# A change to a kernel

A Trainium2 kernel in Tile. Each change is traced through the code before it is run; then its result is given, and at the end why.

## The inputs

From the reference program:

~~~python
D_MODEL = 1024
BATCH = 1
SEQ = 1024
DEPTH = 2
GRID_W = 64
CTX_LEN = 256
HEAD_DIM = 64
N_Q_HEADS = 8
N_KV_HEADS = 2
Q_PER_KV = N_Q_HEADS // N_KV_HEADS
ATTN_WIDTH = N_Q_HEADS * HEAD_DIM
KV_WIDTH = N_KV_HEADS * HEAD_DIM
N_FOURIER_GROUPS = 8
FOURIER_GROUP_DIM = 64
FOURIER_WIDTH = N_FOURIER_GROUPS * FOURIER_GROUP_DIM
MIX_WIDTH = ATTN_WIDTH + FOURIER_WIDTH
IN_WIDTH = ATTN_WIDTH + 2 * KV_WIDTH + FOURIER_WIDTH
WINDOW = 128
BLOCK = 128
FFN_HIDDEN = -(-8 * D_MODEL // (3 * 256)) * 256
ROPE_THETA = 10000.0
ROPE_PAIRS_PER_AXIS = HEAD_DIM // 4
RMS_EPS = 1e-6
N_MOD = 6
NEG_INF = -1e30
kernel_name = 'hybrid_fourier_windowed_gqa_dit_block'
_drawn_inputs = setup_inputs
def setup_inputs(seed: int = 0) -> dict:
    key = jax.random.key(seed)
    ks = jax.random.split(key, 17)
    f32 = jnp.float32
    D = D_MODEL
    def nrm(k, shape, s):
        return jax.random.normal(k, shape, f32) * s
    return {
        'x': nrm(ks[0], (BATCH, SEQ, D), 1.0),
        'c': nrm(ks[1], (BATCH, D), 1.0),
        'ctx': nrm(ks[2], (BATCH, CTX_LEN, D), 1.0),
        'c_ctx': nrm(ks[3], (D,), 1.0),
        'w_ada': nrm(ks[4], (DEPTH, D, N_MOD * D), 0.5 * D ** -0.5),
        'b_ada': nrm(ks[5], (DEPTH, N_MOD * D), 0.02),
        'norm_pre_mix': 1.0 + nrm(ks[6], (DEPTH, D), 0.05),
        'norm_post_mix': 1.0 + nrm(ks[7], (DEPTH, D), 0.05),
        'norm_pre_ffn': 1.0 + nrm(ks[8], (DEPTH, D), 0.05),
        'norm_post_ffn': 1.0 + nrm(ks[9], (DEPTH, D), 0.05),
        'w_in': nrm(ks[10], (DEPTH, D, IN_WIDTH), D ** -0.5),
        'w_out': nrm(ks[11], (DEPTH, MIX_WIDTH, D), MIX_WIDTH ** -0.5),
        'w_fourier': nrm(ks[12], (DEPTH, N_FOURIER_GROUPS, FOURIER_GROUP_DIM, FOURIER_GROUP_DIM), FOURIER_GROUP_DIM ** -0.5),
        'sink': nrm(ks[13], (DEPTH, N_Q_HEADS), 0.5),
        'w_gate': nrm(ks[14], (DEPTH, D, FFN_HIDDEN), D ** -0.5),
        'w_up': nrm(ks[15], (DEPTH, D, FFN_HIDDEN), D ** -0.5),
        'w_down': nrm(ks[16], (DEPTH, FFN_HIDDEN, D), FFN_HIDDEN ** -0.5),
    }
def setup_inputs(seed=0):
    import zlib
    import numpy as np
    out = dict(_drawn_inputs(seed))
    spreads = {}
    factors = {'norm_pre_mix': 2.73, 'norm_post_mix': 2.752, 'norm_post_ffn': 2.807, 'sink': 64.0}
    for name, (base, spread) in spreads.items():
        noise = np.random.default_rng([zlib.crc32(name.encode()), seed]).standard_normal(out[name].shape)
        drawn = base * np.exp(spread * noise) if base else spread * noise
        out[name] = __import__('jax').numpy.asarray(drawn.astype(out[name].dtype))
    for name, factor in factors.items():
        out[name] = (out[name] * factor).astype(out[name].dtype)
    return out
~~~

## The kernel

This version passes the check below. Parts that the changes do not touch are left out, as marked.

~~~python
from itertools import chain
import numpy as np
import concourse.bacc as bacc
import concourse.bass as bass
import concourse.tile as tile
from concourse import mybir
from concourse.bass_utils import run_bass_kernel_spmd
F32 = mybir.dt.float32
F32R = mybir.dt.float32r
BF16 = mybir.dt.bfloat16
F16 = mybir.dt.float16
I32 = mybir.dt.int32
# ... lines 13 to 15 left out
L = 2
P = 128
D = 1024
KD = D // P
S = 1024
C = 256
T = C + S
BW = 640
HD = 64
NB = S // P
# ... lines 26 to 36 stand in the diff
def constants():
    f32 = np.float32
    c = np.zeros((P, NCONST), f32)
    c[:, ID0:ID0 + P] = np.eye(P, dtype=f32)
    c[:, ON0:ON0 + P] = 1.0
# ... lines 42 to 55 left out
    row = (pos // 64).astype(f32)
# ... lines 57 to 79 left out
def layout(inputs):
# ... lines 81 to 88 left out
    o["wada"] = w.transpose(0, 3, 1, 5, 6, 4, 2).reshape(L, 3, 2, KD, P, 1024)
    o["cvec"] = np.stack([a["c"][0], a["c_ctx"]]).reshape(2, 2, 4, P).transpose(1, 0, 2, 3).reshape(16, P)
    b = a["b_ada"].reshape(L, 3, 2, KD, P)
    o["bada"] = b.transpose(4, 0, 1, 3, 2).reshape(P, L, 48)
    g = np.stack([a[n] for n in ("norm_pre_mix", "norm_post_mix", "norm_pre_ffn", "norm_post_ffn")], axis=1)
    o["gain"] = g.reshape(L, 4, KD, P).transpose(3, 0, 1, 2)
    w = a["w_in"].reshape(L, KD, P, 10, P)
    w = w[:, :, :, [4, 5, 0, 1, 2, 3, 6, 7, 8, 9], :]
# ... lines 97 to 104 stand in the diff
        s = slice(HD * b, HD * b + HD)
        w[:, s, :, s] = f[:, :, b].transpose(0, 2, 1, 3)
    o["wfour"] = w
    o["sink"] = np.broadcast_to(a["sink"][None], (P, L, 8))
    return o
def mix(*parts):
    live = [[g, 0, n] for g, n in parts]
    while live:
        p = min(live, key=lambda e: e[1] / e[2])
        c = next(p[0], StopIteration)
        if c is StopIteration:
            live.remove(p)
        else:
            p[1] += 1 if c is None else c
def run(*gens):
    for g in gens:
        for _ in g:
            pass
def steps(gen, n):
    for _ in range(n):
        next(gen, None)
def part(gen, n):
    for _ in range(n):
        if next(gen, StopIteration) is StopIteration:
            return
        yield
# ... lines 131 to 133 left out
def cost(m, k, w):
    return m * k * 3 * w / 2400
# ... lines 136 to 143 left out
        for blk in range(1 if ctx else (C + P * self.k1 - 1) // BW + 1):
# ... lines 145 to 152 left out
        s = net.sc.tile([P, 1024], F32, tag="sc", name="score")
# ... lines 154 to 169 left out
        hs = slice(h, h + 1)
# ... lines 171 to 173 left out
        with net.tc.high_priority(offset=AHEAD_OF):
# ... lines 175 to 178 left out
        tp = net.ps.tile([P, 512], F32, tag="ps", name="tp")
# ... lines 180 to 184 left out
        parts = 1 if net.whole else 2
        pt = [net.PT[(net.npt + e) % len(net.PT)][:, 0:256 * n] for e in range(parts)]
        net.npt += parts
        with net.tc.high_priority(offset=AHEAD_OF):
# ... lines 189 to 198 left out
            self.pv = net.ps.tile([P, 384], F32, tag="ps", name="pv")
# ... lines 200 to 220 left out
class Net:
    def __init__(self, tc, pools, io):
        self.tc, self.nc, self.io = tc, tc.nc, io
        nc = self.nc
        (one, self.raw, self.w, self.tmp, self.rp, self.qsp, self.sm, self.sc, self.ps, *self.ar) = pools
        self.X = one.tile([P, KD, T], F32, name="X")
        self.arena = [None, None]
        self.new_arena(0)
        self.A = one.tile([P, 8 * BW + 4], F32, name="A")
# ... lines 230 to 239 left out
        self.Y = self.A[:, 0:8 * BW].rearrange("p (k n) -> p k n", k=KD)
        self.cst = one.tile([P, NCONST - 2 * P], F32, name="cst")
        self.bf = one.tile([P, 3 * P], BF16, name="bf")
        self.half = one.tile([P, KD, 2, 2], F32, name="half")
# ... lines 244 to 246 left out
        self.gain = one.tile([P, L, 4, KD], F32, name="gain")
        self.bf1 = one.tile([P, P], BF16, name="bf1")
        self.sink = one.tile([P, L, 8], BF16, name="sink")
        self.mhalf = one.tile([P, 8], F32, name="mhalf")
        self.mod = [one.tile([P, 3, KD, 2, 2], F32, name=f"mod{l}") for l in range(L)]
        self.scl = [one.tile([P, 4, KD, 2], F32, name=f"scl{l}") for l in range(L)]
        self.fsc = [one.tile([P, 2, KD, 2], F32, name=f"fsc{l}") for l in range(L)]
        self.fpow = [one.tile([P, 2, 1], I32, name=f"fpow{l}") for l in range(L)]
# ... lines 255 to 270 stand in the diff
        nc.sync.dma_start(self.bada[:], io["bada"])
        sink = self.tmp.tile([P, L, 8], F32, tag="t", name="sink0")
        nc.sync.dma_start(sink[:], io["sink"])
        msk = self.tmp.tile([P, 2 * P], F32, tag="t", name="msk")
        nc.sync.dma_start(msk[:], io["const"][:, ML0:NCONST])
        self.ident = self.cst[:, ID0:ID0 + P]
# ... lines 277 to 287 left out
        for i in range(3):
            row = slice(32 * i, 32 * i + 1)
            nc.vector.tensor_copy(self.sink[row], sink[row])
            if i < 2:
                nxt = slice(32 * i + 32, 32 * i + 33)
                part = self.tmp.tile([P, L, 8], BF16, tag="t", name="part")
# ... lines 294 to 309 left out
    def halves(self, i, shape, types, name):
        return [self.ar[i].tile(shape, t, tag=f"half{n}", name=f"{name}{n}") for n, t in enumerate(types)]
    def new_arena(self, i, second=F32R):
        self.arena[i] = self.halves(i, [P, 8 * BW], (F32R, second), f"arena{i}")
        return self.arena[i]
    def both(self, arena, c0=0, c1=BW):
        at = lambda k, i: BW * (2 * (k % 4) + i)
# ... lines 317 to 330 left out
            t = self.ps.tile([P, 512], F32, tag="ps", name="accn")
            yield a, a + h, t[:, 0:h], [(t[:, 0:h], 0, h)]
    def psum(self, w):
        t = self.sc.tile([P, 1024], F32, tag="sc", name="acc")
        if w > 512:
            h = w // 2
            return t[:, 512 - h:512 + h], [(t[:, 512 - h:512], 0, h), (t[:, 512:512 + h], h, w)]
        return t[:, 0:w], [(t[:, 0:w], 0, w)]
    def weight(self, src, w=1024):
        nc = self.nc
        raw = self.raw.tile([P, 1024], F32, tag="raw", name="raw")
        self.loaded = nc.sync.dma_start(raw[:, 0:w], src)
        hi = self.w.tile([P, 1024], F32R, tag="w", name="hi")
        lo = self.w.tile([P, 1024], F32R, tag="w", name="lo")
# ... lines 345 to 348 left out
        nc, one, n = self.nc, float(1 << 23), bits.shape[1]
# ... lines 350 to 357 left out
        ps = self.ps.tile([P, 2 * NP], F32, tag="ps", name="wsum")[:, 0:b - a]
# ... lines 359 to 362 left out
    def norms(self, l):
        for i in range(2 * AHEAD):
            self.start(l, i)
            yield
        self.factor(l, 0, 2 * AHEAD)
# ... lines 368 to 370 left out
    def load(self, l, i):
        raw = [self.raw.tile([P, 1024], F32, tag="raw", name="raw") for _ in range(2)]
        for j in range(2):
            self.loaded = self.nc.sync.dma_start(raw[j][:], self.io[("wgate", "wup")[i % 2]][l, i // 2 + NP * j])
        return raw
    def start(self, l, i):
        raw = self.load(l, i)
# ... lines 378 to 382 left out
    def copy(self, l, i, j, n):
        return self.wc[l, i // 2, i % 2, j].rearrange("p (e n) -> p e n", e=2)[:, :, 0:n]
    def sums(self, l, i, raw, out, keep):
        nc = self.nc
        s = self.sp[l][:, 0, i:i + 1].bitcast(F32)
        made = []
# ... lines 389 to 393 left out
        def parts(j, src):
            hi, lo = out(j)
            nc.scalar.activation(hi, src, AF.Copy, scale=s)
            nc.vector.scalar_tensor_tensor(lo, src, s, hi, op0=ALU.mult, op1=ALU.subtract)
            if keep:
                nc.scalar.dma_start(self.copy(l, i, j, self.WIDE[j])[:, 0], hi)
                made.append((j, lo))
        q = slice(0, 512), slice(512, 1024)
        a11, a12, a21, a22 = raw[0][:, q[0]], raw[0][:, q[1]], raw[1][:, q[0]], raw[1][:, q[1]]
        parts(0, raw[0][:])
# ... lines 404 to 413 stand in the diff
        parts(3, raw[1][:])
        yield
        store()
    def ahead(self, l):
        def out(j):
            t = self.w.tile([P, 2, 1024], F16, tag="w", name="wa")
            return [t[:, e, 0:self.WIDE[j]] for e in range(2)]
        for i in range(2 * AHEAD):
            yield from self.sums(l, i, self.load(l, i), out, True)
    def wino(self, l, i, raw=None):
        tiles = [self.w.tile([P, 2048], F16, tag="w", name="ww") for _ in range(4)]
# ... lines 425 to 448 left out
    def ada(self, l, units, ahead, spare, rest=0.5):
        nc = self.nc
        todo = [(u, q) for u in units for q in range(4)]
        raws, spare = [], list(spare)
        def load():
            if todo:
                u, q = todo.pop(0)
                if spare:
                    raw = spare.pop(0)
                else:
                    raw = self.raw.tile([P, 1024], F32, tag="raw", name="wada")[:].rearrange("p (k n) -> p k n", k=2)
                self.loaded = nc.sync.dma_start(raw, self.io["wada0"][u, q].rearrange("p (k n) -> p k n", k=2))
                raws.append(raw)
        def finish(u, t):
            p2 = self.ps.tile([P, 8], F32, tag="ps", name="ada2")
# ... lines 464 to 478 left out
            ps = self.ps.tile([P, 512], F32, tag="ps", name="ada")
# ... lines 480 to 514 left out
        ps = self.ps.tile([P, P], F32, tag="ps", name="fps")
        nc.tensor.matmul(ps[0:1, :], col, self.ident, start=True, stop=True)
        nc.vector.tensor_reduce(m[0:1, :], ps[0:1, :], axis=AX.X, op=ALU.max)
        ps = self.ps.tile([P, 8], F32, tag="ps", name="fps")
# ... lines 519 to 523 left out
        scl, sh = self.scl[l][:, 2, :, 0:nj], self.mod[l][:, 1, :, 1, 0:nj]
# ... lines 525 to 529 left out
        ps = self.highest(m[:, 2:3])
# ... lines 531 to 533 left out
        for i, src in enumerate((scl, sh)):
            nc.vector.tensor_scalar(self.fsc[l][:, i, :, 0:nj], src, a, None, op0=ALU.mult)
    def modulation(self, l, parts):
        nc, part = self.nc, self.half
# ... lines 538 to 557 left out
    def stats(self, src, w, key):
        nc = self.nc
        s = self.rp.tile([P, BW], F32, tag="r", name="ssq")
        for k in range(KD):
            if k == 0:
                nc.scalar.activation(s[:, 0:w], src(k), AF.Square)
            else:
                t = self.tmp.tile([P, BW], F32, tag="t", name="sq")
                nc.scalar.activation(t[:, 0:w], src(k), AF.Square)
                nc.vector.tensor_tensor(s[:, 0:w], s[:, 0:w], t[:, 0:w], op=ALU.add)
            if k % 2:
                yield
        n = w // P
        ps = self.ps.tile([P, 8], F32, tag="ps", name="nps")
        for t in range(n):
            nc.tensor.matmul(ps[:, t:t + 1], s[:, P * t:P * t + P], self.ones[:, 0:1], start=True, stop=True)
        m = self.sm.tile([P, 8], F32, tag="nm", name="nm")
        r = self.sm.tile([P, 8], F32, tag="nr", name="nr")
        e = self.sm.tile([P, 8], F32, tag="ne", name="ne")
        m, r, e = m[:, 0:n], r[:, 0:n], e[:, 0:n]
        with self.tc.high_priority(offset=1000):
            nc.vector.tensor_scalar(m, ps[:, 0:n], 1.0 / D, EPS, op0=ALU.mult, op1=ALU.add)
            nc.gpsimd.tensor_tensor(r, m, self.mhalf[:, 0:n], op=ALU.pow)
            nc.vector.tensor_tensor(e, r, r, op=ALU.mult)
            nc.vector.tensor_tensor(e, e, m, op=ALU.mult)
            nc.vector.tensor_scalar(e, e, -0.5, 1.5, op0=ALU.mult, op1=ALU.add)
            nc.vector.tensor_tensor(r, r, e, op=ALU.mult)
        self.rs[key] = r
        yield
# ... lines 587 to 607 stand in the diff
        for s0, s1, j in self.segs(a, b):
            c = slice(s0 - a, s1 - a)
            self.nc.vector.scalar_tensor_tensor(out[:, c], src[:, c], scl[:, k, j:j + 1], r[:, c],
                                                op0=ALU.mult, op1=ALU.mult)
    def shifted(self, l, a, b, k, t, arena):
        hh, hl = self.both(arena)(k)
        for s0, s1, j in self.segs(a, b):
            c = slice(s0 - a, s1 - a)
            sh = self.mod[l][:, 0, k, 0, j:j + 1]
# ... lines 617 to 625 stand in the diff
        scl, sh = self.fsc[l][:, 0], self.fsc[l][:, 1]
        r = self.spread(key, w)
        yield
        def parts(k, c, src):
            n = src.shape[1] // h
            src = src.rearrange("p (c n) -> p c n", c=n)
            hi, lo = (G[k // 2][:, k % 2, e, c:c + n, 0:h] for e in range(2))
            nc.scalar.copy(hi, src)
            nc.vector.tensor_tensor(lo, src, hi, op=ALU.subtract)
        for k in range(KD // 2):
# ... lines 636 to 643 left out
            one, two = u
# ... lines 645 to 647 left out
            nc.vector.tensor_tensor(one[:, 0:h], one[:, h:w], one[:, 0:h], op=ALU.subtract)
            nc.vector.tensor_tensor(one[:, h:w], two[:, h:w], one[:, h:w], op=ALU.subtract)
            parts(k, 3, one)
            nc.vector.tensor_tensor(two[:, h:w], two[:, h:w], one[:, 0:h], op=ALU.subtract)
            nc.vector.tensor_tensor(two[:, 0:h], two[:, 0:h], two[:, h:w], op=ALU.subtract)
            parts(k, 5, two)
            yield
    def postnorm(self, l, which, a, b, done=None, share=False, y=None):
# ... lines 656 to 675 stand in the diff
        for mt in order:
            a = C if (l == 1 and blk == 0 and mt >= 2) else b0
            w = b1 - a
            wt = self.weight(self.io["win"][l, mt])
            for r0, r1, ps, parts in self.regions(w, narrow and mt != 1):
                yield from self.gemm([(parts, wt)], self.both(self.H, a - b0 + r0), KD)
                self.evac(mt, ps, a + r0, a + r1)
            self.ready.add((l, blk, mt))
# ... lines 684 to 690 left out
    def evac(self, mt, ps, a, b):
        nc = self.nc
        w = b - a
        if mt == 0:
            kr = self.tmp.tile([P, BW], F32, tag="t", name="kr")
            self.rope(kr, ps, a, b)
            for g in range(2):
                sl = slice(HD * g, HD * g + HD)
                hi, lo = self.KHI[g], self.KLO[g]
# ... lines 700 to 709 left out
                p2 = self.ps.tile([P, 512], F32, tag="ps", name="vps")
# ... lines 711 to 738 left out
        blk = q0 // BW
# ... lines 740 to 781 left out
        self.nc.vector.tensor_tensor(lo, src, hi.bitcast(F32), op=ALU.subtract)
    def fourier(self, l):
        nc, X, H = self.nc, self.X, self.both(self.H, 0, 512)
        assert all((l, b, m) in self.ready for b in range(2) for m in range(6, 10))
# ... lines 786 to 808 left out
        now = fold(0)
        for i, c0 in ((0, CC0), (1, SS0)):
            ps = self.ps.tile([P, 512], F32, tag="ps", name="abps")
# ... lines 812 to 819 left out
                ps = self.ps.tile([P, 512], F32, tag="ps", name="v12")
# ... lines 821 to 825 left out
        wp = self.ps.tile([P, 8], F32, tag="ps", name="wps")
# ... lines 827 to 832 left out
                ps = self.ps.tile([P, 512], F32, tag="ps", name="pq")
# ... lines 834 to 866 left out
            ps = self.ps.tile([P, 512], F32, tag="ps", name="vc")
# ... lines 868 to 878 left out
            po = self.ps.tile([P, C], F32, tag="ps", name="fc")
# ... lines 880 to 889 left out
    def outproj(self, l, a, b, narrow=False):
# ... lines 891 to 894 left out
        for k in range(KD):
            self.split(*self.both(self.H, 0, w)(k), self.X[:, k, a:b])
        yield 0.1
        for m in range(KD):
            wt = self.weight(self.io["wout"][l, m])
# ... lines 900 to 909 stand in the diff
        def begin():
            if fresh:
                i = fresh.pop(0)
                raws[i] = self.start(l, i)
        def ready(m):
            i = 2 * m[1] + m[2]
            if m[1] >= AHEAD and i not in both:
# ... lines 917 to 919 left out
        def matrix(blk, f, kind):
# ... lines 921 to 924 left out
            g, to = self.GT[j], self.GT[2 * kind + j]
            one = self.ps.tile([P, 512], F32, tag="ps", name="p1")[:, 0:h]
            rest = self.sc.tile([P, 1024], F32, tag="sc", name="p2")
            two, three = rest[:, 0:h], rest[:, 512:512 + h]
            def product(ps, a, c, start):
                w, o = ops[a]
                for k in range(KD // 2):
                    for t, (e, x) in enumerate(((0, 0), (1, 0), (0, 1))):
                        at = 1024 * e + o + P * k
                        nc.tensor.matmul(ps, w[:, at:at + P], G[k // 2][:, k % 2, x, c, 0:h], start=(start and k + t == 0),
                                         stop=(k == KD // 2 - 1 and t == 2), skip_group_check=True)
            C21, C22, C11, C12 = (to[:, q, 0:h] for q in range(4))
# ... lines 937 to 953 left out
            if kind == 0:
                nc.scalar.activation(to[:, 1:4, 0:h], to[:, 1:4, 0:h], AF.Silu, scale=inv)
            else:
                nc.vector.scalar_tensor_tensor(to[:, 1:4, 0:h], to[:, 1:4, 0:h], inv, g[:, 1:4, 0:h],
                                               op0=ALU.mult, op1=ALU.mult)
            yield
            product(one, 3, 5, False)
            if kind == 0:
                nc.scalar.activation(C21, one, AF.Silu, scale=inv)
# ... lines 963 to 968 stand in the diff
            e = self.he[:, blk, f:f + 1]
# ... lines 970 to 988 stand in the diff
        for m, after in zip(seq + [None], seq[1:] + [None, None]):
            if m == (1, AHEAD - 1, 0):
                begin()
            now = matrix(*m) if m else iter(())
            for n, who in enumerate((now, now, before, now, before, now, now)):
                if who is not None and next(who, 0) is None:
# ... lines 995 to 1010 stand in the diff
        self.nc.vector.tensor_reduce(self.dmax[:], ss[:], axis=AX.X, op=ALU.max)
    def down_scale(self, blk):
# ... lines 1013 to 1019 stand in the diff
            nc.vector.scalar_tensor_tensor(m[:, 1:2], m[:, 0:1], m[:, 0:1], self.dmax[:], op0=ALU.mult, op1=ALU.mult)
            nc.vector.tensor_scalar(sq[:], m[:, 1:2], 1e-30, None, op0=ALU.max)
            ps = self.ps.tile([P, 8], F32, tag="ps", name="dsum")[:, 0:1]
# ... lines 1023 to 1076 stand in the diff
    def program(self):
        nc = self.nc
        A, B = (0, BW), (BW, T)
        for k in range(KD):
            nc.sync.dma_start(self.X[:, k, 0:BW], self.io["xin"][:, k, 0:BW])
        spare = [self.X[:, 2 * i:2 * i + 2, BW:BW + 512] for i in range(4)]
        spare += [self.A[:, 1024 * i:1024 * i + 1024].rearrange("p (k n) -> p k n", k=2) for i in range(5)]
        early = self.ada(0, range(4), (4, 12), spare)
        next(early)
# ... lines 1086 to 1092 stand in the diff
        for u in range(4):
            steps(early, 6)
            steps(pre, 2)
            steps(ops, 2)
        with self.tc.issue_after(self.loaded.ins):
            self.rope_tables()
            for k in range(KD):
                nc.sync.dma_start(self.X[:, k, BW:T], self.io["xin"][:, k, BW:T])
        work = self.ada(0, range(4, 12), (), [], 1.7)
        first, side = iter(()), self.xstats(*B, "B")
        for l in range(L):
            last = l == L - 1
            self.turn_to(l)
            if l == 0:
                steps(side, 4)
                run(self.inproj0(tiles, weights, out))
# ... lines 1109 to 1115 stand in the diff
                mix((self.inproj(l, 0, (1, 0, 2, 3, 4, 5)), cost(6, KD, BW - C)), (side, 8))
            blocks = [A, B] if l == 0 else [(C, C + 512), (C + 512, T)]
            w = blocks[0][1] - blocks[0][0]
            queries = [(False, n) for n in range(NB)]
            if l == 0:
                queries = [(True, 0), (True, 1)] + queries
            fill = chain(self.inproj(l, 0, (6, 7, 8, 9) if l == 0 else (9,)), self.operands(l, *B),
                         self.inproj(l, 1, range(10), True), self.fourier(l), self.outproj(l, *blocks[0], True))
            early = chain(self.norms(l), self.ahead(l)) if l == 0 else iter(())
            mix((fill, FILL[l]), (self.attn(l, queries), ATT[l]), (work, 20), (early, 8 * AHEAD))
# ... lines 1126 to 1138 stand in the diff
                         self.prenorm(l, *blocks[0], "A", self.G[0]))
            mix((self.outproj(l, *blocks[1]), cost(KD, KD, w)), (side, 29))
            self.G[1] = operands(l % 2)
            side = chain(self.postnorm(l, 0, *blocks[1], spill), self.xstats(*blocks[1], "B"),
                         self.prenorm(l, *blocks[1], "B", self.G[1]))
            mod = lambda *parts: iter(()) if last else self.modulation(l + 1, parts)
            one = 84 * w / 4800
# ... lines 1146 to 1177 stand in the diff
    arrays = {**layout(inputs), **constants()}
    arrays = {n: np.ascontiguousarray(arrays[n]) for n in INS}
    nc = bacc.Bacc("TRN2", target_bir_lowering=False, num_devices=1, dynamic_dma_scratch_size=1024)
    io = {n: nc.dram_tensor("in_" + n, a.shape, mybir.dt.from_np(a.dtype), kind="ExternalInput").ap()
          for n, a in arrays.items()}
    io["out"] = nc.dram_tensor("out", (P, KD, S), F32, kind="ExternalOutput").ap()
# ... lines 1184 to 1189 left out
def build(tc, io):
    psum = bass.MemoryType.PSUM
    with (tc.tile_pool(name="one", bufs=1) as one, tc.tile_pool(name="raw", bufs=4) as raw,
          tc.tile_pool(name="w", bufs=8) as w, tc.tile_pool(name="ar0", bufs=1) as ar0,
          tc.tile_pool(name="ar1", bufs=1) as ar1, tc.tile_pool(name="tmp", bufs=5) as tmp, tc.tile_pool(name="rp", bufs=2) as rp,
          tc.tile_pool(name="qsp", bufs=2) as qsp, tc.tile_pool(name="sm", bufs=4) as sm,
          tc.tile_pool(name="sc", bufs=2, space=psum) as sc, tc.tile_pool(name="ps", bufs=4, space=psum) as ps):
        net = Net(tc, (one, raw, w, tmp, rp, qsp, sm, sc, ps, ar0, ar1), io)
        net.program()
~~~

## The check

Each version is built for the chip and then run in the instruction-level simulator with its race detector on. The run must end, and the outputs must be finite and agree with the reference within bounds. A version can fail by a data race, a semaphore race, a deadlock, NaN or inf, wrong values, a read of memory that it has not written, or a refusal by the build. The simulator fills memory that was never written with NaN and refuses most reads of bytes that still belong to an earlier tile. Tile gives a tile its slot at its first write; tiles of one tag take their slots in the order in which the code first writes them, while other ready work may be reordered; a deadlock over slots is found when the kernel is built. The race detector takes semaphore waits and drains, with what follows from them, as order. Queue order serves between TensorE's matmuls and transposes, except in the row-tile case below; on another engine it does not order a compute instruction's write after an earlier compute instruction's read, whatever the distance. It also counts as data races, when nothing orders them, two engines on one PSUM bank and 32-partition quadrant, reads included; two matmuls from different row tiles of one tiling mode into one bank and quadrant; and two Pool instructions in which different Q7 cores both read or both write the same 16 partitions, the cores being counted from each operand's start partition. A wait on an engine's compute instruction covers its earlier compute instructions. Most reads of SBUF or PSUM bytes last written under another tensor's name are refused, padding included.

## Change 1, to the kernel above

~~~diff
--- before.py
+++ after.py
@@ -26,11 +26,14 @@
 HID = 2816
 KH_ = HID // P
 NP = KH_ // 2
-PAIRS = [(0, 4), (4, 8), (8, 11)]
+DUOS = [(f, min(f + 2, NP)) for f in range(0, NP, 2)]
 HB = BW // 2
 AHEAD_OF = 400
 AHEAD = 4
-KEPT = 8
+KEPT = (0, 1, 4, 5)
+ORDERS = [(0, 1, 4, 5, 2, 3, 6, 7, 8, 9, 10), tuple(range(NP))]
+LOOK = 3
+SEVEN = [(1, 3, 0), (5, 2, 0), (2, 0, 0), (4, 1, 1), (3, 1, 0), (6, 0, 1), (0, 2, 1)]
 EPS = 1e-6
 NEG = -1e30
 ID0, ON0, CC0, SS0, SEL0, ML0, MR0, NCONST = 0, 128, 256, 384, 512, 514, 642, 770
@@ -97,8 +100,8 @@
     o["win"] = w.transpose(0, 3, 2, 1, 4).reshape(L, 10, P, 1024)
     for n, m in (("w_out", KD), ("w_gate", KH_), ("w_up", KH_)):
         o[n.replace("_", "")] = a[n].reshape(L, KD, P, m, P).transpose(0, 3, 2, 1, 4).reshape(L, m, P, 1024)
-    w = a["w_down"].reshape(L, 2, NP, P, KD, P)[:, ::-1]
-    o["wdown"] = w.transpose(0, 4, 3, 2, 1, 5).reshape(L, KD, P, HID)
+    w = a["w_down"].reshape(L, 2, NP, P, 2, KD // 2, P)[:, :, :, :, ::-1]
+    o["wdown"] = w.transpose(0, 5, 3, 2, 4, 1, 6).reshape(L, KD // 2, P, 512 * NP)
     w = np.zeros((L, P, 4, P), np.float32)
     f = a["w_fourier"].reshape(L, 4, 2, HD, HD)
     for b in range(2):
@@ -255,16 +258,17 @@
         self.sp = [one.tile([P, 2, 2 * NP], I32, name=f"sp{l}") for l in range(L)]
         self.pe = one.tile([P, 2 * NP], I32, name="pe")
         self.ss = one.tile([P, 2, 2 * NP], F32, name="ss")
-        self.dss = one.tile([P, KD * len(PAIRS)], F32, name="dss")
+        self.dss = one.tile([P, KD // 2 * len(DUOS)], F32, name="dss")
         self.dmax = one.tile([P, 1], F32, name="dmax")
         self.he = one.tile([P, 2, NP], I32, name="he")
         self.dn = [one.tile([P, NP], F32, name=f"dn{i}") for i in range(2)]
         self.dback = [one.tile([P, 2, 1], I32, name=f"dback{i}") for i in range(2)]
+        self.dneg = [one.tile([P, 1], F32, name=f"dneg{i}") for i in range(2)]
         self.inv = [one.tile([P, 2 * NP], F32, name=f"inv{l}") for l in range(L)]
         self.cs = tc.dram_tile([2, 2, 512], F32, name="cs")
         self.xs = tc.dram_tile([P, KD, T], F32, name="xs")
         self.wc = tc.dram_tile([L, AHEAD, 2, 4, P, 2048], F16, name="wc")
-        self.hs = tc.dram_tile([2, NP, 2, P, 2 * BW], F16, name="hs")
+        self.hs = tc.dram_tile([2, NP, P, 14 * HB], F16, name="hs")
         nc.sync.dma_start(cin[:], io["cin"])
         nc.sync.dma_start(self.cst[:], io["const"][:, 0:ML0])
         nc.sync.dma_start(self.gain[:], io["gain"])
@@ -404,10 +408,11 @@
         parts(1, a22)
         yield
         store()
-        nc.vector.tensor_tensor(a22, a21, a22, op=ALU.add)
-        nc.vector.tensor_tensor(a21, a11, a21, op=ALU.subtract)
-        nc.vector.tensor_tensor(a11, a22, a11, op=ALU.subtract)
-        nc.vector.tensor_tensor(a12, a12, a11, op=ALU.subtract)
+        eng = nc.vector if keep else nc.gpsimd
+        eng.tensor_tensor(a22, a21, a22, op=ALU.add)
+        eng.tensor_tensor(a21, a11, a21, op=ALU.subtract)
+        eng.tensor_tensor(a11, a22, a11, op=ALU.subtract)
+        eng.tensor_tensor(a12, a12, a11, op=ALU.subtract)
         parts(2, raw[0][:])
         yield
         store()
@@ -587,21 +592,24 @@
     def spread(self, key, w):
         nc = self.nc
         r = self.rs.pop(key)
-        ps = self.sc.tile([P, 1024], F32, tag="sc", name="rps")
-        for t in range(w // P):
-            nc.tensor.transpose(ps[:, P * t:P * t + P], r[:, t:t + 1].broadcast_to([P, P]), self.ident)
         rr = self.rp.tile([P, BW], F32, tag="r", name="r")
-        nc.scalar.copy(rr[:, 0:w], ps[:, 0:w])
+        for a in range(0, w, 384):
+            b = min(w, a + 384)
+            ps = self.ps.tile([P, 512], F32, tag="ps", name="rps")
+            for t in range(a // P, b // P):
+                nc.tensor.transpose(ps[:, P * t - a:P * t + P - a], r[:, t:t + 1].broadcast_to([P, P]), self.ident)
+            nc.scalar.copy(rr[:, a:b], ps[:, 0:b - a])
         return rr
     def xstats(self, a, b, key):
         return self.stats(lambda k: self.X[:, k, a:b], b - a, key)
-    def scaled(self, l, which, a, b, key):
+    def scaled(self, l, a, b, key, x=None):
+        x = x or (lambda k: self.X[:, k, a:b])
         yield
         yield
         r = self.spread(key, b - a)
         yield
         for k in range(KD):
-            self.scale(self.scl[l][:, 0], a, b, r, k, self.X[:, k, a:b])
+            self.scale(self.scl[l][:, 0], a, b, r, k, x(k), x(k))
             yield
     def scale(self, scl, a, b, r, k, out, src=None):
         src = self.X[:, k, a:b] if src is None else src
@@ -617,9 +625,9 @@
             self.nc.scalar.activation(hh[:, c], t[:, c], AF.Identity, bias=sh)
             self.nc.vector.scalar_tensor_tensor(hl[:, c], t[:, c], sh, hh[:, c].bitcast(F32),
                                                 op0=ALU.add, op1=ALU.subtract)
-    def operands(self, l, a, b):
+    def operands(self, l, a, b, x=None):
         for k in range(KD):
-            self.shifted(l, a, b, k, self.X[:, k, a:b], self.arena[l % 2])
+            self.shifted(l, a, b, k, x(k) if x else self.X[:, k, a:b], self.arena[l % 2])
             yield 0.1
     def prenorm(self, l, a, b, key, G):
         nc, w, h = self.nc, b - a, (b - a) // 2
@@ -656,20 +664,19 @@
         nc = self.nc
         w = b - a
         src = self.io["xin"] if l == 0 and which == 0 else self.xs
-        x = lambda k: self.X[:, k, a:b]
-        y = y or x
-        yield from self.stats(y, w, "post")
+        x = y or (lambda k: self.X[:, k, a:b])
+        yield from self.stats(x, w, ("post", a))
         yield
         yield
-        r = self.spread("post", w)
+        r = self.spread(("post", a), w)
         for k in range(KD):
             res = self.tmp.tile([P, BW], F32, tag="t", name="res")[:, 0:w]
             nc.sync.dma_start(res, src[:, k, a:b])
-            self.scale(self.scl[l][:, 1 + 2 * which], a, b, r, k, x(k), y(k))
+            self.scale(self.scl[l][:, 1 + 2 * which], a, b, r, k, x(k), x(k))
             eng = nc.gpsimd if share and k % 2 == 0 else nc.vector
             eng.tensor_tensor(x(k), res, x(k), op=ALU.add)
             if done:
-                done(k, a, b)
+                done(k, a, b, x(k))
             yield
     def inproj(self, l, blk, order, narrow=False):
         b0, b1 = BW * blk, BW * blk + BW
@@ -900,10 +907,18 @@
             for r0, r1, ps, parts in self.regions(w, narrow):
                 yield from self.gemm([(parts, wt)], self.both(self.H, r0), KD)
                 nc.scalar.copy(self.X[:, m, a + r0:a + r1], ps)
+    def cells(self, flat, h):
+        return [v.rearrange("p (e n c) -> p e n c", e=2, c=h) for v in flat]
+    def beside(self, half, i, h):
+        at = 14 * h * i
+        return self.cells([half[:, at + 4 * h * j:at + min(4 * h * j + 4 * h, 14 * h)] for j in range(4)], h)
+    def within(self, i, a, b):
+        row = lambda k: self.X[:, k, a:b].bitcast(F16)
+        w = b - a
+        return self.cells([row(4 * i), row(4 * i + 1), row(4 * i + 2), row(3)[:, w * i:w * i + w]], w // 2)
     def keep(self, f, blocks):
-        a, b = blocks[f // 4]
-        return [self.X[:, 2 * (f % 4) + e, a:b].bitcast(F16) for e in range(2)]
-    def ffn_up(self, l, blocks, seq):
+        return self.within(f % 4, *blocks[f // 4])
+    def ffn_up(self, l, blocks, seq, hooks):
         nc, h = self.nc, (blocks[0][1] - blocks[0][0]) // 2
         fresh = [2 * f + k for f in range(AHEAD, NP) for k in range(2)]
         raws, both = {}, {}
@@ -963,6 +978,12 @@
                 yield
                 return
             nc.vector.scalar_tensor_tensor(C21, one, inv, g[:, 0, 0:h], op0=ALU.mult, op1=ALU.mult)
+            t13, t24 = (self.tmp.tile([P, 2, HB], F32, tag="t", name="hsum") for _ in range(2))
+            T1, T3, T2, T4 = (t[:, i, 0:h] for t in (t13, t24) for i in range(2))
+            nc.gpsimd.tensor_tensor(T1, C11, C12, op=ALU.subtract)
+            nc.gpsimd.tensor_tensor(T3, C22, C12, op=ALU.add)
+            nc.gpsimd.tensor_tensor(T2, C22, T1, op=ALU.subtract)
+            nc.gpsimd.tensor_tensor(T4, T2, C21, op=ALU.subtract)
             src = to[:, :, 0:h]
             mx = self.sm.tile([P, 1], F32, tag="mx", name="hm")
             sp = self.sm.tile([P, 1], I32, tag="sp", name="hp")
@@ -970,19 +991,20 @@
             nc.vector.tensor_reduce(mx[:], src, axis=AX.XY, op=ALU.max, apply_absolute_value=True)
             nc.vector.tensor_scalar(mx[:], mx[:], 1e-30, None, op0=ALU.max)
             nc.vector.tensor_scalar(e, mx[:].bitcast(I32), 23, None, op0=ALU.logical_shift_right)
-            nc.vector.tensor_scalar(sp[:], e, -float(1 << 23), 268.0 * (1 << 23), op0=ALU.mult, op1=ALU.add)
+            nc.vector.tensor_scalar(sp[:], e, -float(1 << 23), 266.0 * (1 << 23), op0=ALU.mult, op1=ALU.add)
             s = sp[:].bitcast(F32)
-            kept = blk == 0 and f < KEPT
-            if kept:
-                hi, lo = self.keep(f, blocks)
-            else:
-                hi, lo = (self.tmp.tile([P, 4 * HB], F16, tag="t", name="hid")[:, 0:4 * h] for _ in range(2))
-            hv, lv = (v.rearrange("p (q n) -> p q n", q=4) for v in (hi, lo))
-            nc.scalar.activation(hv, src, AF.Copy, scale=s)
-            nc.vector.scalar_tensor_tensor(lv, src, s, hv, op0=ALU.mult, op1=ALU.subtract)
-            if not kept:
-                for part, v in enumerate((hi, lo)):
-                    nc.sync.dma_start(self.hs[blk, f, part, :, 0:4 * h], v)
+            kept = self.keep(f, blocks) if blk == 0 and f in KEPT else None
+            for j, v in ((0, to[:, 0:2, 0:h]), (3, to[:, 2:3, 0:h]), (1, t13[:, :, 0:h]), (2, t24[:, :, 0:h])):
+                if kept:
+                    hi, lo = (kept[j][:, e] for e in range(2))
+                else:
+                    n = (2 if j == 3 else 4) * h
+                    t = self.tmp.tile([P, 4 * HB], F16, tag="t", name="hid")[:, 0:n]
+                    hi, lo = (t.rearrange("p (e n c) -> p e n c", e=2, c=h)[:, e] for e in range(2))
+                nc.scalar.activation(hi, v, AF.Copy, scale=s)
+                nc.vector.scalar_tensor_tensor(lo, v, s, hi, op0=ALU.mult, op1=ALU.subtract)
+                if not kept:
+                    nc.sync.dma_start(self.hs[blk, f, :, 4 * h * j:4 * h * j + n], t)
             yield
         c = 12 * h / 2400
         before = None
@@ -995,16 +1017,16 @@
                     yield c
                 if n == 4 and after:
                     ready(after)
-                if n == 1 and m == (1, NP - 1, 1):
-                    self.down_scale(0)
+                if (m, n) in hooks:
+                    hooks[m, n]()
             before = now
     def down_norms(self, l):
         ss = self.dss
         n = 0
-        for m in range(KD):
-            for p0, p1 in PAIRS:
-                raw = self.raw.tile([P, 1024], F32, tag="raw", name="raw")[:, 0:2 * P * (p1 - p0)]
-                self.nc.sync.dma_start(raw, self.io["wdown"][l, m, :, 2 * P * p0:2 * P * p1])
+        for m in range(KD // 2):
+            for f0, f1 in DUOS:
+                raw = self.raw.tile([P, 1024], F32, tag="raw", name="raw")[:, 0:512 * (f1 - f0)]
+                self.nc.sync.dma_start(raw, self.io["wdown"][l, m, :, 512 * f0:512 * f1])
                 self.nc.scalar.activation(raw, raw, AF.Square, accum_out=ss[:, n:n + 1])
                 n += 1
                 yield 1
@@ -1013,7 +1035,7 @@
         nc, r = self.nc, self.dn[blk]
         one = float(1 << 23)
         with self.tc.high_priority(offset=1000):
-            nc.vector.tensor_scalar(r[:].bitcast(I32), self.he[:, blk], one, -14 * one, op0=ALU.mult, op1=ALU.add)
+            nc.vector.tensor_scalar(r[:].bitcast(I32), self.he[:, blk], one, -12 * one, op0=ALU.mult, op1=ALU.add)
             m = self.sm.tile([P, 2], F32, tag="fm", name="dm")
             sq = self.sm.tile([P, 1], BF16, tag="sq", name="dq")
             nc.vector.tensor_reduce(m[:, 0:1], r[:], axis=AX.X, op=ALU.max)
@@ -1023,54 +1045,106 @@
             nc.tensor.matmul(ps, self.bf1[:], sq[:], start=True, stop=True)
             self.power(self.dback[blk], ps.bitcast(I32), 24, 204)
             nc.vector.tensor_scalar(r[:], r[:], self.dback[blk][:, 0].bitcast(F32), None, op0=ALU.mult)
+            nc.vector.tensor_scalar(self.dneg[blk][:], self.dback[blk][:, 1].bitcast(F32), -1.0, None, op0=ALU.mult)
+    def fetch(self, blk, f):
+        at = 0
+        for v in self.places[blk][f]:
+            n = 2 * v.shape[2] * v.shape[3]
+            self.nc.sync.dma_start(v.rearrange("p e n c -> p (e n c)"), self.hs[blk, f, :, at:at + n])
+            at += n
     def hidden(self, l, blocks):
-        w2 = 2 * (blocks[0][1] - blocks[0][0])
-        near, far = (self.halves(i, [P, 4, 2, 2 * BW], (F16, F16), "hid") for i in (1 - l % 2, l % 2))
-        n = NP - KEPT
-        places = [[self.keep(f, blocks) for f in range(KEPT)] + [[near[i // 4][:, i % 4, e, 0:w2] for e in range(2)] for i in range(n)],
-                  [[near[(n + i) // 4][:, (n + i) % 4, e, 0:w2] for e in range(2)] for i in range(n)]
-                  + [[far[i // 4][:, i % 4, e, 0:w2] for e in range(2)] for i in range(KEPT)]]
-        def read(blk, f):
-            for e in range(2):
-                self.nc.sync.dma_start(places[blk][f][e], self.hs[blk, f, e, :, 0:w2])
-        def rest():
-            for f in range(NP):
-                read(1, f)
-                yield
-        for f in range(KEPT, NP):
-            read(0, f)
-        return places, rest()
-    def ffn_down(self, l, blk, places, c0, c1, dst):
-        nc, w = self.nc, c1 - c0
-        back = self.dback[blk][:, 1].bitcast(F32)
+        (a0, b0), _ = blocks
+        h = (b0 - a0) // 2
+        self.near = self.halves(1 - l % 2, [P, 32 * HB], (F16, F16), "hid")
+        self.places = [{f: self.keep(f, blocks) for f in KEPT}, {f: self.within(f - 2, a0, b0) for f in (2, 3)}]
+        for i, (f, g) in enumerate(((2, 4), (3, 5), (6, 6), (7, 7))):
+            self.places[0][f] = self.places[1][g] = self.beside(self.near[i // 2], i % 2, h)
+    def hidden_far(self, l, h):
+        far = self.halves(l % 2, [P, 32 * HB], (F16, F16), "hid")
+        p, q = self.places
+        for i, f in enumerate((8, 9, 10)):
+            p[f] = q[f] = self.beside(far[i // 2], i % 2, h)
+        q[0] = self.beside(far[1], 1, h)
+        ends = [t[:, 28 * h:32 * h] for t in (*self.near, *far)]
+        q[1] = self.cells([*ends[:3], ends[3][:, 0:2 * h]], h)
+    def down_weights(self, l, blk, m, f, raw):
+        nc = self.nc
+        q = lambda i, j: raw[:, P * i:P * j]
+        r = self.dn[blk][:, f:f + 1]
+        nc.gpsimd.tensor_tensor(q(4, 6).rearrange("p (i c) -> p i c", i=2), q(1, 3).rearrange("p (i c) -> p i c", i=2),
+                                q(0, 1).unsqueeze(1).broadcast_to([P, 2, P]), op=ALU.subtract)
+        nc.gpsimd.tensor_tensor(q(6, 7), q(4, 5), q(2, 3), op=ALU.add)
+        nc.gpsimd.tensor_tensor(q(7, 8), q(3, 4), q(6, 7), op=ALU.subtract)
+        t = self.w.tile([P, 2, 1024], F16, tag="w", name="wd")
+        hi, lo = (t[:, e, 0:7 * P] for e in range(2))
+        nc.scalar.activation(hi, q(1, 8), AF.Copy, scale=r)
+        nc.vector.scalar_tensor_tensor(lo, q(1, 8), r, hi, op0=ALU.mult, op1=ALU.subtract)
+        return t
+    def ffn_down(self, l, blk, w, dst, free=None):
+        nc, h = self.nc, w // 2
+        back, neg = self.dback[blk][:, 1].bitcast(F32), self.dneg[blk][:]
+        todo = [(m, f) for m in range(KD // 2) for f in ORDERS[blk]]
+        raws, made = [], []
+        def load():
+            if todo:
+                m, f = todo.pop(0)
+                raw = self.raw.tile([P, 1024], F32, tag="raw", name="raw")
+                nc.sync.dma_start(raw[:, 0:512], self.io["wdown"][l, m, :, 512 * f:512 * f + 512])
+                raws.append((m, f, raw))
+        def make():
+            if not raws:
+                load()
+            if raws:
+                made.append(self.down_weights(l, blk, *raws.pop(0)))
+        for _ in range(LOOK):
+            load()
+        yield 0
+        for _ in range(LOOK):
+            make()
+        yield 0
+        if self.acc is None:
+            self.acc = [self.ps.tile([P, 512], F32, tag="ps", name="dacc") for _ in range(3)]
+            two = [self.sc.tile([P, 1024], F32, tag="sc", name="dacc") for _ in range(2)]
+            self.acc += [t[:, 512 * i:512 * i + 512] for t in two for i in range(2)]
+        acc = [a[:, 0:h] for a in self.acc]
+        stt = lambda out, i, by, add: nc.vector.scalar_tensor_tensor(out, acc[i], by, add, op0=ALU.mult, op1=ALU.add)
         t = 0
-        for m in range(KD):
-            ps, parts = self.psum(w)
-            for p0, p1 in PAIRS:
-                n = 2 * P * (p1 - p0)
-                raw = self.raw.tile([P, 1024], F32, tag="raw", name="raw")
-                nc.sync.dma_start(raw[:, 0:n], self.io["wdown"][l, m, :, 2 * P * p0:2 * P * p1])
-                wt = self.w.tile([P, 2, 1024], F16, tag="w", name="wd")
-                for f in range(p0, p1):
-                    c = slice(2 * P * (f - p0), 2 * P * (f - p0) + 2 * P)
-                    r = self.dn[blk][:, f:f + 1]
-                    nc.scalar.activation(wt[:, 0, c], raw[:, c], AF.Copy, scale=r)
-                    nc.vector.scalar_tensor_tensor(wt[:, 1, c], raw[:, c], r, wt[:, 0, c], op0=ALU.mult, op1=ALU.subtract)
-                for f in range(p0, p1):
-                    xs = [v.rearrange("p (s n) -> p s n", s=2)[:, :, c0:c1] for v in places[blk][f]]
-                    for s in range(2):
-                        k = slice(2 * P * (f - p0) + P * s, 2 * P * (f - p0) + P * s + P)
-                        for i, (e, x) in enumerate(((0, 0), (1, 0), (0, 1))):
-                            for out, u, v in parts:
-                                nc.tensor.matmul(out, wt[:, e, k], xs[x][:, s, u:v], start=(f + s + i == 0),
-                                                 stop=(f == NP - 1 and s == 1 and i == 2))
-                                t += (v - u) / 2400
+        for m in range(KD // 2):
+            C11, C12, C21, C22 = (dst(m + 4 * i)[:, h * j:h * j + h] for i in range(2) for j in range(2))
+            order = ORDERS[blk]
+            for group in [order[i:i + 1] for i in range(NP - 3)] + [order[NP - 3:]]:
+                while (raws or todo) and len(made) < len(group) + LOOK:
+                    make()
+                now = [(f, made.pop(0)) for f in group]
+                for i, (a, j, c) in enumerate(SEVEN):
+                    for f, wt in now:
+                        for n, (e, x) in enumerate(((0, 0), (1, 0), (0, 1))):
+                            nc.tensor.matmul(acc[i], wt[:, e, P * a:P * a + P], self.places[blk][f][j][:, x, c],
+                                             start=(f == order[0] and n == 0), stop=(f == order[-1] and n == 2))
+                            t += h / 2400
+                    if len(group) > 1:
+                        with self.tc.high_priority(offset=100):
+                            if i == 0:
+                                nc.scalar.activation(C11, acc[0], AF.Copy, scale=back)
+                            elif i == 1:
+                                stt(C12, 1, back, C11)
+                            elif i == 2:
+                                stt(C11, 2, back, C11)
+                            elif i == 3:
+                                stt(C21, 3, neg, C12)
+                            elif i == 4:
+                                stt(C22, 4, back, C21)
+                                stt(C12, 4, back, C12)
+                            elif i == 5:
+                                stt(C12, 5, back, C12)
+                            else:
+                                stt(C21, 6, neg, C21)
                     if t > GRAIN:
                         yield t
                         t = 0
-            nc.scalar.activation(dst(m), ps, AF.Copy, scale=back)
-            yield t
-            t = 0
+                if free and m == KD // 2 - 1:
+                    for f in group:
+                        free(f)
     def rope_tables(self):
         self.nc.sync.dma_start(self.COS, self.io["rope"][:, 0])
         self.nc.sync.dma_start(self.SIN, self.io["rope"][:, 1])
@@ -1086,7 +1160,7 @@
         tiles = (1, 0, 2)
         weights = [self.weight(self.io["win"][0, mt]) for mt in tiles]
         run(self.xstats(*A, "A"))
-        pre = self.scaled(0, 0, *A, "A")
+        pre = self.scaled(0, *A, "A")
         ops = self.operands(0, *A)
         next(early), steps(pre, 3)
         out = [list(self.regions(BW, i == 2)) for i in range(3)]
@@ -1109,7 +1183,7 @@
             else:
                 mix((self.inproj(l, 0, (6, 7, 8)), cost(3, KD, BW - C)), (first, 9))
                 self.rope_tables()
-            side = chain(side, self.scaled(l, 0, *B, "B"))
+            side = chain(side, self.scaled(l, *B, "B"))
             if l == 0:
                 mix((self.inproj(l, 0, (3, 4, 5)), cost(3, KD, BW)), (side, 10))
             else:
@@ -1126,13 +1200,10 @@
             def operands(i):
                 return [t[:].rearrange("p (k e c n) -> p k e c n", k=2, e=2, c=7)
                         for t in self.halves(i, [P, 2 * 2 * 7 * HB], (F16, F16), "ffn")]
-            def spill(k, a, b):
-                nc.sync.dma_start(self.xs[:, k, a:b], self.X[:, k, a:b])
-            def done(k, a, b, last=last):
-                if last:
-                    nc.sync.dma_start(self.io["out"][:, k, a - C:b - C], self.X[:, k, a:b])
-                else:
-                    nc.sync.dma_start(self.xs[:, k, a:b], self.X[:, k, a:b])
+            def spill(k, a, b, v):
+                nc.sync.dma_start(self.xs[:, k, a:b], v)
+            def done(k, a, b, v, last=last):
+                nc.sync.dma_start(self.io["out"][:, k, a - C:b - C] if last else self.xs[:, k, a:b], v)
             self.G = [operands(1 - l % 2), None]
             self.ffn_scale(l)
             side = chain(self.postnorm(l, 0, *blocks[0], spill, share=True), self.xstats(*blocks[0], "A"),
@@ -1146,32 +1217,49 @@
             seq = [(blk, f, kind) for blk in range(2) for f in range(AHEAD) for kind in range(2)]
             seq += [(blk, f, kind) for f in range(AHEAD, NP - 1) for kind in range(2) for blk in range(2)]
             seq += [(blk, NP - 1, kind) for blk in range(2) for kind in range(2)]
-            up = self.ffn_up(l, blocks, seq)
+            self.acc = None
+            first = lambda m: self.Y[:, m, 0:w]
+            (a0, b0), (a1, b1) = blocks
+            follow = {1: (2, 3), 3: (4, 5), 7: (6, 7), 10: (8, 9, 10)}
+            def free(f):
+                for g in follow.get(f, ()):
+                    self.fetch(1, g)
+            down = [self.ffn_down(l, 0, w, first, free),
+                    self.ffn_down(l, 1, w, lambda m: self.X[:, m, a1:b1])]
+            def early():
+                next(down[0])
+                self.hidden(l, blocks)
+                for f in (2, 3, 6, 7):
+                    self.fetch(0, f)
+            up = self.ffn_up(l, blocks, seq, {((1, NP - 1, 0), 5): early, ((1, NP - 1, 1), 1): lambda: self.down_scale(0),
+                                              ((1, NP - 1, 1), 5): lambda: next(down[0])})
             mix((part(up, 14 * AHEAD - 2), 2 * AHEAD * one), (side, 46))
             mix((part(up, 14 * AHEAD - 7), 2 * AHEAD * one), (self.down_norms(l), 24))
-            mix((up, one * (44 - 4 * AHEAD)), (mod(0, 1), 64), (iter(()) if last else self.norms(l + 1), 2 * AHEAD))
-            places, rest = self.hidden(l, blocks)
-            down = lambda blk, c0, c1, dst: (self.ffn_down(l, blk, places, c0, c1, dst), cost(KD, KH_, c1 - c0))
-            first = lambda m: self.Y[:, m, 0:w]
-            (a0, b0), (a1, b1) = blocks
+            mix((up, one * (44 - 4 * AHEAD)), (mod(0, 1, 2), 96), (iter(()) if last else self.norms(l + 1), 2 * AHEAD))
+            self.hidden_far(l, w // 2)
+            for f in (8, 9, 10):
+                self.fetch(0, f)
+            def rest():
+                for f in range(2):
+                    self.fetch(1, f)
+                    yield
             norm = self.postnorm(l, 1, a0, b0, done, y=first)
+            c = 42 * NP * w / 2400
             if not last:
-                pre, side = self.ahead(l + 1), mod(2)
-                mix(down(0, 0, w, first), (part(pre, 4 * AHEAD), 4 * AHEAD), (side, 32), (rest, 14))
+                pre = self.ahead(l + 1)
+                mix((down[0], c), (part(pre, 4 * AHEAD), 4 * AHEAD), (rest(), 4))
                 self.down_scale(1)
-                side = chain(norm, self.xstats(*A, "A"), self.scaled(l + 1, 0, *A, "A"))
-                mix(down(1, 0, w, lambda m: self.X[:, m, a1:b1]), (side, 32), (pre, 8 * AHEAD))
+                side = chain(norm, self.stats(first, w, "A"), self.scaled(l + 1, *A, "A", first))
+                mix((down[1], c), (side, 32), (pre, 4 * AHEAD))
                 self.new_arena((l + 1) % 2)
-                run(self.operands(l + 1, *A))
+                run(self.operands(l + 1, *A, first))
                 first, side = self.postnorm(l, 1, a1, b1, done), self.xstats(*B, "B")
             else:
-                mix(down(0, 0, w, first), (rest, 14))
+                mix((down[0], c), (rest(), 4))
                 self.down_scale(1)
-                h = w // 2
-                m = a1 + h
-                mix(down(1, 0, h, lambda k: self.X[:, k, a1:m]), (norm, 13))
-                mix(down(1, h, w, lambda k: self.X[:, k, m:b1]), (self.postnorm(l, 1, a1, m, done), 14))
-                run(self.postnorm(l, 1, m, b1, done, share=True))
+                mix((down[1], c), (norm, 16))
+                m = a1 + w // 2
+                mix((self.postnorm(l, 1, a1, m, done, share=True), 14), (self.postnorm(l, 1, m, b1, done, share=True), 14))
 INS = ["xin", "cin", "cvec", "wada0", "wada", "bada", "gain", "win", "wout", "wgate", "wup", "wdown", "wfour", "sink",
        "const", "rope", "tabs", "alt"]
 def kernel(**inputs):
~~~

### Trace

1. The hunks, in order.
- Constants: `DUOS`, `KEPT = (0, 1, 4, 5)`, `ORDERS`, `LOOK = 3`, `SEVEN`.
- `layout`: `wdown` becomes [L, 4, P, 512·11], four 128-column quadrants per f.
- `__init__`: `dss` has 24 columns, new `dneg`, `hs` rows of 14·HB fp16.
- `sums`: four adds move to Pool when `keep` is false.
- `spread`: tag "ps" tiles, each filled with at most 384 columns, instead of tag "sc".
- `scaled`, `operands`, `postnorm`: optional source; postnorm with `y` works in place in `Y`.
- `cells`, `beside`, `within`, `keep`: seven operand pairs per f.
- `ffn_up`: Pool sums T1..T4 in tag "t", exponent 266, four stores per f, `hooks`.
- `down_norms`, `down_scale`: new slices, -12, `dneg`.
- `fetch`, `hidden`, `hidden_far`, `down_weights`, `ffn_down`: seven-product scheme on 3 "ps" and 2 "sc" tiles.
- `program`: hooks, `follow`, `free`, new mixes.

2. Places. With h = 320, `beside` uses 14h per f, twice, then `ends` at 28h:32h; the half holds 32·HB. `within(i)` takes X rows 4i..4i+2 (2w = 4h fp16 each) and row 3 at w·i, 2h long. `keep(f)`: f = 0, 1 sit in block 0 columns, f = 4, 5 (f % 4 = 0, 1) in block 1 columns. Row 7 stays free. Stores land at 0, 4h, 8h, 12h with n = 4h, 4h, 4h, 2h; `fetch` advances `at` the same way. The layouts agree.

3. Algebra. Raw quadrants q0..q3 = a, b, c, d; q4 = b−a, q5 = c−a, q6 = b+c−a, q7 = d−q6. Index `a` of `SEVEN` is q(1+a). With H11, H12, H21, H22 = C11, C12, C21, C22 of `to` (order C21, C22, C11, C12):
P0 = c·H11, P1 = q6·T2, P2 = b·H21, P3 = q5·T3, P4 = q4·T1, P5 = q7·H22, P6 = b·... index (0,2,1) gives q1 = b with T4, and (2,0,0) gives q3 = d with H21; so P2 = d·H21, P6 = b·T4.
Output C11 = P0+P2 = c·H11 + d·H21. The layout reverses the output-half axis, order (out half, hidden half): a, b belong to out half 1, c, d to out half 0. So c·H11 + d·H21 is out half 0, first tokens, provided H11 is hidden half 0; the removed reversal and `s=2` view over (C21, C22, C11, C12) indicate that.
T1 = H11−H12, T3 = H22+H12, T2 = H22−H11+H12, T4 = T2−H21.
C21 = P0+P1−P3−P6. H11: c − q6 + b = a. H12: q6 − (c−a) − b = 0. H22: 0. H21: b. That is a·H11 + b·H21.
C22 = P0+P1−P3+P4. H11: c − q6 + b − a = 0. H12: q6 − c + a − b + a = a. H22: q6 − c + a = b.
C12 = P0+P1+P4+P5. H11: 0. H12: q6 − b + a = c. H22: q6 + d − q6 = d.
All four match, and C22 reads C21 at i = 4 before i = 6 changes it.

4. Scales. The hidden multiplier drops by 4 (268→266); `r` grows by 4 (-14→-12). T4 is at most 4·max; scaled max is below 2^13, so T4 stays under 2^15, finite in fp16. `dback` derives from max(r)²·`dmax`, so the weight scale renormalises; the body of `power` is left out. q7 sums four entries, each far below the norm over 1024 values. No overflow follows from the printed lines.

5. Operand legality. The Pool instructions read `to`, the tag "t" sums and `raw`; `raw` is SBUF, `GT` is declared in omitted lines and is written as a staging tile. All span 128 partitions from 0, so core k touches only its own 16. Each `stt` has one PSUM input. Each `acc` is at most 320 fp32 within its own bank, with `start` at `order[0]`, n = 0, where ORDERS both begin at 0.

6. PSUM slots. The accumulators take 3 of 4 "ps" slots and both "sc" slots from the first matmul of `down[0]` to the end of `down[1]`. Who else allocates meanwhile? `stats` (nps), `spread` (rps), `down_scale` (dsum): all "ps", each released by its own evacuation, so one slot cycles. `ahead` uses only "w" and "raw". `mod(2)` was moved before. Does `self.acc` get made too early? The two hooks run `next(down[0])` twice, stopping at the second `yield 0`; the `self.acc` lines run only at the mix, after `ffn_up`. Layer 1's `inproj` follows after `down[1]` releases.

7. Tag "raw", 4 slots. `early` loads 3 tiles at (1,10,0), consumed at (1,10,1) after `down_scale(0)`. Does another user need two meanwhile? `norms(l+1)` has 9 steps of weight 8 over the whole mix; its eighth `start` comes at progress 7/8, and its generator ends once the others reach 1 or more. The loads all precede the hook near the end: 28 matrices, hook in the 27th. `fresh` is consumed earlier by `begin`. In `ffn_down`, `raws` is empty after the first three, so `make` loads and consumes at once; `ahead` holds 2, leaving 2.

8. Tag "w", 8 slots. At the second hook the up weights for i = 21 hold 4 and `make` takes 3: 7. In the loop, `made` reaches len(group)+3: 4 usually, 6 for the last group. `sums` in `ahead` keeps one "wa" tile across a yield until `store()`, which precedes the next `parts`. Peak 7, within 8.

9. Tag "t", 5 slots: t13, t24 live, four "hid" tiles rotate through the rest, each freed by its DMA; the first two depend only on `to`. Side tiles are short-lived, though prenorm's pair `u` is declared out of view; 2+2+1 fits.

10. Arena halves. `early` allocates `near` in arena 1−l%2, which holds G[0]; block 0's last matrices (0,10,·) precede (1,10,0) in `seq`, so G[0] is finished. `far` replaces G[1] after `up` is exhausted. `new_arena` follows `down[1]`.

11. Fetch order. Block 0: 2, 3, 6, 7 in `early`, 8, 9, 10 afterwards. Block 1: 0, 1 in `rest`. On m = 3, order 0, 1, 4, 5, 2, 3, 6, 7, 8–10: `free(1)` refills block 0's X columns with 2, 3; `free(3)` refills near[0] with 4, 5; `free(7)` near[1]; `free(10)` far. All 11 are written after the last reads. Does the final `free(10)` run? `mix` exhausts the generator. Block 1 output overwrites X[:, :, a1:b1], where f = 4, 5 are dead. Block 0's result stays in `Y`, so `stats`, `scaled` and `operands` take `first`; `done` stores to `xs` before the in-place scale, a tracked dependency on tile A. Key ("post", a) separates the two final postnorms, which hold two "r" tiles, then two more after release.

12. Weighing. Algebra, layouts, scales and slot counts close. The riskiest access is the refill `fetch(1, g)` over live operands, closed by `if free and m == KD // 2 - 1`. Remaining risk lies in omitted lines (`begin` timing, `Y` aliases, `power`). The forecast is a pass.

Verdict before the run: it passes the check (chance of passing: 66 in 100).

### Result

The version passed the check. It also gave the right result on a Trainium2 chip.

## Why change 1 passed

A near version deadlocked:

~~~text
DeadlockException: Deadlock detected!
Tile raw_11869 (needed by I-11871, InstDMACopy from kernel.py::378) is waiting for a slot of tag 'raw' (without tag= or offset=, a tile's tag is its name) of pool 'raw' (bufs=4); all of that tag's slots are held by raw_11756, raw_11764, raw_11860, raw_11868.
If the tiles on a line above must be live at the same time, raise bufs= for their tag or give some of them another tag.
  line 1271, in kernel: with tile.TileContext(nc, schedule_with_timeline_sim=True) as tc:
~~~

From that version to this one:

~~~diff
--- before.py
+++ after.py
@@ -1093,7 +1093,8 @@
                 raws.append((m, f, raw))
         def make():
+            if not raws:
+                load()
             if raws:
                 made.append(self.down_weights(l, blk, *raws.pop(0)))
-                load()
         for _ in range(LOOK):
             load()
@@ -1113,5 +1114,5 @@
             order = ORDERS[blk]
             for group in [order[i:i + 1] for i in range(NP - 3)] + [order[NP - 3:]]:
-                while raws and len(made) < len(group) + LOOK:
+                while (raws or todo) and len(made) < len(group) + LOOK:
                     make()
                 now = [(f, made.pop(0)) for f in group]
~~~

The near version ran out of slots of tag "raw" (`bufs=4`), which `ffn_down` shares with `ahead` in `mix((down[0], c), (part(pre, ...)), ...)`. `load(l, i)` takes two "raw" tiles at once.

In the near version `make` called `load()` after every `down_weights`, so `LOOK` = 3 tiles stayed loaded and unconsumed. With the pair that makes 5 against 4. The message fits: `raw_11869` waits, `raw_11868` is likely the first of the pair, and `raw_11756`, `raw_11764`, `raw_11860` are likely the prefetched `wdown` tiles.

The cycle likely closes through tag "w". Those three are freed only when their "wd" tiles are written. Tiles of one tag are first written in code order, so the "wd" tiles follow the "wa" tile of `parts(1, a22)`, which reads `raw[1]`, the waiting tile. The slot limit comes from the message, and the count comes from the code.

`load` is the same in the passing version. There `if not raws: load()` inside `make` loads a tile and consumes it in the same call, so after the opening three `ffn_down` holds no "raw" tile across a yield. `while (raws or todo)` keeps the loop calling `make` once `raws` is empty.

The trace in hindsight. Step 7 decided it: "`make` loads and consumes at once; `ahead` holds 2".

Step 8 is false in "keeps one "wa" tile across a yield" and "Peak 7": `parts(0, ...)` and `parts(1, a22)` both run before the first yield, so two are held, and the peak is 6 + 2 = 8 of 8.

Step 12 named the refill `fetch(1, g)` as riskiest; the near run points to the "raw" slots.

Steps 4 (`power`), 5 (`GT`), 7 (`begin`, the end of `norms`), 8 (`store`, `wino`) and 9 (`u`) rested on left-out lines. The pass and the right result on the chip settle those doubts for these inputs.

To carry over. When a change adds a prefetch to a generator that `mix` interleaves with others, add up per tag the tiles each generator holds across a yield, including tiles taken as a pair, and compare the sum with `bufs`. Then check whether freeing the held tiles needs a tile of another tag that the code first writes after a tile of that tag which reads the waiting one.
